# A change to a kernel

A Trainium2 kernel in Tile. Each change is traced through the code before it is run; then its result is given, and at the end why.

## The inputs

From the reference program:

~~~python
D_MODEL = 1024
BATCH = 1
SEQ = 1024
DEPTH = 1
N_MIXERS = 2
N_A_LAYERS = (DEPTH + N_MIXERS - 1) // N_MIXERS
N_B_LAYERS = DEPTH // N_MIXERS
A_HEADS = D_MODEL // 128
A_HEAD_DIM = 128
A_V_DIM = 128
Q_RANK = 256
KV_RANK = 256
IDX_HEADS = 8
IDX_DIM = 64
TOPK_MAX = 256
Q_BLOCK = 128
A_IN = Q_RANK + KV_RANK + IDX_DIM + IDX_HEADS
NUM_BUCKETS = 32
MAX_DISTANCE = 128
G_HEADS = 4
G_KD = D_MODEL // 2
G_VD = D_MODEL
G_DK = G_KD // G_HEADS
G_DV = G_VD // G_HEADS
G_RANK = 16
GATE_TAU = 16.0
CHUNK = 64
B_IN = 2 * G_KD + 2 * G_VD + G_RANK
D_FF = 2816
CONV_WIDTH = 3
EPS = 1e-6
kernel_name = "hybrid_dsa_gla_convffn"
_drawn_inputs = setup_inputs
def setup_inputs(seed: int = 0) -> dict:
    key = jax.random.key(seed)
    ks = iter(jax.random.split(key, 40))
    f32 = jnp.float32
    def w(shape, fan_in):
        return jax.random.normal(next(ks), shape, f32) * fan_in ** -0.5
    def gain(shape):
        return 1.0 + 0.05 * jax.random.normal(next(ks), shape, f32)
    def small(shape, s=0.02):
        return s * jax.random.normal(next(ks), shape, f32)
    nA, nB = N_A_LAYERS, N_B_LAYERS
    return {
        "x": jax.random.normal(next(ks), (BATCH, SEQ, D_MODEL), f32),
        "c": jax.random.normal(next(ks), (BATCH, D_MODEL), f32),
        "rel_bias": small((NUM_BUCKETS, A_HEADS), 0.2),
        "a_w_in": w((nA, D_MODEL, A_IN), D_MODEL),
        "a_g_cq": gain((nA, Q_RANK)),
        "a_g_ckv": gain((nA, KV_RANK)),
        "a_w_uq": w((nA, Q_RANK, A_HEADS * A_HEAD_DIM), Q_RANK),
        "a_w_uk": w((nA, A_HEADS, A_HEAD_DIM, KV_RANK), A_HEAD_DIM),
        "a_w_uv": w((nA, A_HEADS, KV_RANK, A_V_DIM), KV_RANK),
        "a_w_qi": w((nA, Q_RANK, IDX_HEADS * IDX_DIM), Q_RANK),
        "a_w_o": w((nA, A_HEADS * A_V_DIM, D_MODEL), A_HEADS * A_V_DIM),
        "b_w_in": w((nB, D_MODEL, B_IN), D_MODEL),
        "b_w_g2": w((nB, G_RANK, G_KD), G_RANK),
        "b_b_g": small((nB, G_KD)),
        "b_g_norm": gain((nB, G_VD)),
        "b_w_o": w((nB, G_VD, D_MODEL), G_VD),
        "ada_w": w((DEPTH, D_MODEL, 6 * D_MODEL), D_MODEL),
        "ada_b": small((DEPTH, 6 * D_MODEL)),
        "g_mix": gain((DEPTH, D_MODEL)),
        "g_ffn": gain((DEPTH, D_MODEL)),
        "f_w_in": w((DEPTH, D_MODEL, 2 * D_FF), D_MODEL),
        "f_conv_w": w((DEPTH, CONV_WIDTH, D_FF), CONV_WIDTH),
        "f_conv_b": small((DEPTH, D_FF)),
        "f_w_out": w((DEPTH, D_FF, D_MODEL), D_FF),
        "g_final": gain((D_MODEL,)),
    }
def setup_inputs(seed=0):
    import zlib
    import numpy as np
    out = dict(_drawn_inputs(seed))
    spreads = {}
    factors = {'rel_bias': 4.442, 'a_g_cq': 4.461, 'a_g_ckv': 3.092, 'g_mix': 3.35, 'f_conv_b': 6.658}
    for name, (base, spread) in spreads.items():
        noise = np.random.default_rng([zlib.crc32(name.encode()), seed]).standard_normal(out[name].shape)
        drawn = base * np.exp(spread * noise) if base else spread * noise
        out[name] = __import__('jax').numpy.asarray(drawn.astype(out[name].dtype))
    for name, factor in factors.items():
        out[name] = (out[name] * factor).astype(out[name].dtype)
    return out
~~~

## The kernel

This version passes the check below. Parts that the changes do not touch are left out, as marked.

~~~python
import heapq
import math
from contextlib import ExitStack
import numpy as np
import concourse.bass as bass
import concourse.tile as tile
from concourse import mybir
F = mybir.dt.float32
R = mybir.dt.float32r
U = mybir.dt.uint32
BF = mybir.dt.bfloat16
AF = mybir.ActivationFunctionType
OP = mybir.AluOpType
T, D, P = 1024, 1024, 128
NT, KD = T // P, D // P
H, HD, RANK = 8, 128, 256
IH, ID = 8, 64
A_IN = 584
NSEL = 256
DFF = 2816
NF = DFF // P
EPS = 1e-6
MASKED = -1.0e30
# ... lines 24 to 35 stand in the diff
D_LAG = 3
APART = 5
END_DVE = {(1, 0), (1, 1), (3, 0), (3, 1), (5, 0), (5, 1), (7, 1)}
END_LATER = (0.6, 1.9, 0.9, 1.4)
LOAD_AT = (3, 3)
FO_AT = (2, 4, 7)
def body(ctx, tc, a):
    nc = tc.nc
    pe, act, dve, pool = nc.tensor, nc.scalar, nc.vector, nc.gpsimd
    const = ctx.enter_context(tc.tile_pool(name="const", bufs=1))
# ... lines 46 to 52 stand in the diff
        return big_pool.tile(shape, dt, name=name, tag="big")
    def slot(shape, dt, name):
# ... lines 55 to 60 stand in the diff
        return const.tile([P, n], dt, name=name, tag=name, bufs=bufs)
    def split(dst_h, dst_l, src, low):
        act.copy(dst_h, src)
        low.tensor_tensor(dst_l, src, dst_h.bitcast(F), op=OP.subtract)
    def three(out, lh, ll, rh, rl, first, last):
        pe.matmul(out, lh, rh, start=first, stop=False)
        pe.matmul(out, lh, rl, start=False, stop=False)
        pe.matmul(out, ll, rh, start=False, stop=last)
    def pipelined(units, order):
        depth = max(lag for _, lag in order)
        for r in range(len(units) + depth):
# ... lines 72 to 78 stand in the diff
    gmix = small[:, 56:64]
    gffn = small[:, 64:72]
    gcq = small[:, 72:74]
    gckv = small[:, 74:76]
    convw = small[:, 76:142]
# ... lines 84 to 89 stand in the diff
    def mis(n, dt=F):
        o = misc_end[0]
        misc_end[0] = o + n
        v = misc[:, o:o + n]
        return v if dt == F else v.bitcast(dt)
    tri = mis(P)
    ones = const.tile([P, P], F, name="ones")
    pool.memset(ones, 1.0)
    mhalf = col(1, "mhalf")
    pool.memset(mhalf, -0.5)
    cond = col(8, "cond")
    act.activation(cond, c_t, AF.Silu)
    def ada_load(m, k):
# ... lines 103 to 115 stand in the diff
        dve.tensor_tensor(out, ps[:, 0:8], adab[:, m * 8:(m + 1) * 8], op=OP.add)
        return out
    def ada_row(acc, m, name):
        row = slot([P, 1024], F, name)
        nc.sync.dma_start(row, bass.AP(tensor=a["ada_b"].tensor, offset=a["ada_b"].offset + m * D,
                                       ap=[[0, P], [1, D]]))
        ps = bank2("adar")
        for j in range(2):
            pe.matmul(ps[:, j * 512:(j + 1) * 512], ones, acc[:, j * 512:(j + 1) * 512], start=True, stop=True)
        dve.tensor_tensor(row, ps, row, op=OP.add)
        return row
    def ada_all(m):
        acc = slot([P, 1024], F, f"acc{m}")
        for k in range(KD):
            ada_step(acc, ada_load(m, k), k)
        return acc
    ada = {}
    def ada_piece(m, k):
        if k == 0:
            ada[m] = slot([P, 1024], F, f"acc{m}")
        ada_step(ada[m], ada_load(m, k), k)
    def rstd(ss, n, width, name):
        t = cyc(width, name, 4)
        dve.tensor_scalar(t, ss, 1.0 / n, EPS, op0=OP.mult, op1=OP.add)
        r = cyc(width, name + "r", 4)
        pool.tensor_tensor(r, t, mhalf.to_broadcast([P, width]), op=OP.pow)
        return r
    def bc(cols):
        return cols[:, :, None].to_broadcast([P, cols.shape[-1], P])
    def norm(src):
        ss = cyc(1, "ss", 4)
        xn = slot([P, 1024], F, "xn")
        act.activation(xn, src, AF.Square, accum_out=ss)
# ... lines 149 to 162 stand in the diff
        nc.sync.dma_start(x_in[t], a["x"][t * P:(t + 1) * P, :])
    def to_ht(t):
        ps = bank2("xt")
        for k in range(KD):
            pe.transpose(ps[:, k * P:(k + 1) * P], xns[t][:, k * P:(k + 1) * P], ident)
# ... lines 168 to 188 stand in the diff
    win_h = big([P, KD, A_IN], R, "win_h")
    win_l = big([P, KD, A_IN], R, "win_l")
    for k in range(KD):
        act.activation(win_h[:, k], win[k], AF.Copy, scale=a_m[:, k:k + 1])
        dve.scalar_tensor_tensor(win_l[:, k], win[k], a_m[:, k:k + 1], win_h[:, k].bitcast(F),
                                 op0=OP.mult, op1=OP.subtract)
    acc_sh = slot([P, 1024], F, "acc0")
    sh_row = slot([P, A_IN], F, "shrow")
    def shift_row():
        sh_m = ada_cols(acc_sh, 0, "sh_m")
        part = slot([P, A_IN], F, "part")
        for k in range(KD):
# ... lines 201 to 206 left out
        ps = bank2("shr")
# ... lines 208 to 211 left out
    cq_h, cq_l, ck_h, ck_l = {}, {}, {}, {}
    ki_h = slot([P, 1024], R, "kih")
    ki_l = slot([P, 1024], R, "kil")
    w_abs = mis(NT * IH).rearrange("p (t h) -> p t h", t=NT)
    w_sgn = mis(NT * IH).rearrange("p (t h) -> p t h", t=NT)
    c_w = (IH ** -0.5) * (ID ** -0.5)
    ps_a, cn_a = {}, {}
    def a_mm(t):
        h_h, h_l = hts[t]
        ps_a[t] = ps = bank2("win")
        for o0, c0, n in ((0, 0, 256), (512, 256, 328)):
            for k in range(KD):
                three(ps[:, o0:o0 + n], h_h[:, k], h_l[:, k], win_h[:, k, c0:c0 + n], win_l[:, k, c0:c0 + n],
                      k == 0, k == KD - 1)
    raws = {}
    def a_raw(t):
        ps = ps_a[t]
# ... lines 229 to 235 left out
    def a_norm(t):
# ... lines 237 to 243 left out
        rs = rstd(ss, RANK, 2, "rc")
# ... lines 245 to 253 left out
    def a_ct(t):
        cn = cn_a[t]
        hf, o = divmod(t, 4)
# ... lines 257 to 259 left out
        pt = bank2("ct")
# ... lines 261 to 266 left out
        sl = slice(o * P, (o + 1) * P)
# ... lines 268 to 272 left out
    def load_w2(src, c0, name):
        w = slot([P, 2, 512], F, name)
        nc.sync.dma_start(w, src.rearrange("(k p) n -> p k n", p=P)[:, :, c0:c0 + 512])
        wh = slot([P, 2, 512], R, name + "h")
        wl = slot([P, 2, 512], R, name + "l")
        split(wh, wl, w, pool)
        return wh, wl
    w_now = {}
    def prep(key):
        name, g = key
        w_now[key] = load_w2(a[name], g * 512, f"{name}{g}")
    wq = []
    def early():
        wq.extend(load_w2(a["a_w_qi"], 0, "wqi"))
        prep(("w_uv", 0))
        prep(("w_uv", 1))
    ada_w0 = [ada_load(0, k) for k in range(KD)]
    for t in range(4, NT):
        load_x(t)
# ... lines 292 to 312 stand in the diff
    part = shift_row()
    to_ht(5)
    a_in(6)
    a_mm(4)
    a_raw(3)
    shift_row2(part)
    to_ht(6)
    a_in(7)
    a_norm(0)
    a_mm(5)
    a_norm(1)
    to_ht(7)
# ... lines 325 to 327 left out
    a_mm(6)
# ... lines 329 to 334 left out
    a_mm(7)
    a_ct(3)
    a_norm(5)
    a_raw(6)
    kt = big([P, H, T], F, "kt")
    vv = big([P, NT, H * HD], F, "vv")
# ... lines 341 to 389 stand in the diff
                three(o, wq_h[:, k, j * P:(j + 1) * P], wq_l[:, k, j * P:(j + 1) * P],
                      cq_h[hf][:, k, t0:], cq_l[hf][:, k, t0:], k == 0, k == 1)
            v = slice(hf * 512 + t0, hf * 512 + 512)
            act.copy(ta[0:64, v], o[0:64])
# ... lines 394 to 399 stand in the diff
    a_raw(7)
    a_ct(5)
    run_fill()
    a_norm(7)
    run_fill()
    a_ct(6)
# ... lines 406 to 441 stand in the diff
        cand = mis(m, U)
        stepb = mis(m, U)
        cnt = mis(m)
        room = mis(m)
        eq = slot([P, 1024], F, "eq")
        cum = slot([P, 1024], F, "cum")
        def count(op, lim):
            for i, t in enumerate(tiles):
                n = (t + 1) * P
                s = lim if isinstance(lim, float) else lim[:, i:i + 1]
                dve.tensor_scalar(eq[:, :n], score[t][:, :n], s, 0.0, op0=op, op1=OP.add,
                                  accum_out=cnt[:, i:i + 1])
        count(OP.is_ge, 0.0)
        dve.tensor_scalar(b.bitcast(I32), cnt, float(NSEL), -1.0, op0=OP.is_ge, op1=OP.add)
        for bit in range(30, -1, -1):
            dve.tensor_scalar(cand, b, 1 << bit, None, op0=OP.bitwise_xor)
            count(OP.is_ge, cand.bitcast(F))
# ... lines 459 to 461 left out
        count(OP.is_gt, lim)
        dve.tensor_scalar(room, cnt, -1.0, float(NSEL), op0=OP.mult, op1=OP.add)
        for i, t in enumerate(tiles):
            n = (t + 1) * P
            sc = score[t][:, :n]
            dve.tensor_scalar(eq[:, :n], sc, lim[:, i:i + 1], None, op0=OP.is_equal)
            dve.tensor_tensor_scan(cum[:, :n], eq[:, :n], eq[:, :n], 0.0, op0=OP.add, op1=OP.bypass)
            dve.scalar_tensor_tensor(eq[:, :n], cum[:, :n], room[:, i:i + 1], eq[:, :n],
# ... lines 470 to 477 stand in the diff
        for i, t in enumerate(tiles):
            bn = mis(6)
            dve.bn_stats(bn, score[t][:, :256])
            dve.bn_aggr(mv[:, i], bn)
        sd = mis(m)
        pool.tensor_scalar(sd, mv[:, :, 1], 1e-30, None, op0=OP.add)
        pool.tensor_tensor(sd, sd, half.to_broadcast([P, m]), op=OP.pow)
        pt = mis(2 * m).rearrange("p (two m) -> p two m", two=2)
        lo = mis(2 * m).rearrange("p (two m) -> p two m", two=2)
        hi = mis(2 * m).rearrange("p (two m) -> p two m", two=2)
        thr, cnt = pt[:, 0], pt[:, 1]
        t1 = mis(m)
        nthr = mis(m)
        t2 = mis(m)
        mge = mis(m, U)
        mlt = mis(m, U)
# ... lines 494 to 501 left out
        def count(out, share=False):
            if share:
                dve.tensor_scalar(nthr, thr, -1.0, None, op0=OP.mult)
                for i, t in enumerate(tiles):
                    if t in ON_ACT:
                        n = (t + 1) * P
                        jk = slot([P, 1024], F, "jk")
                        act.activation(jk[:, :n], score[t][:, :n], AF.Sign, bias=nthr[:, i:i + 1],
                                       accum_out=out[:, i:i + 1])
            for i, t in enumerate(tiles):
                n = (t + 1) * P
                if not (share and t in ON_ACT):
                    dve.tensor_scalar(junks[i % 2][:, :n], score[t][:, :n], thr[:, i:i + 1], 0.0, op0=OP.is_ge, op1=OP.add,
                                      accum_out=out[:, i:i + 1])
                    yield
            if share:
                for i, t in enumerate(tiles):
                    if t in ON_ACT:
                        n = (t + 1) * P
                        dve.tensor_scalar(out[:, i:i + 1], out[:, i:i + 1], 0.5, n / 2.0, op0=OP.mult, op1=OP.add)
# ... lines 522 to 551 left out
        best = mis(8 * m).rearrange("p (m e) -> p m e", e=8)
        for i, t in enumerate(tiles):
            n = (t + 1) * P
            pen = slot([P, 1024], F, "pen")
            act.activation(pen[:, :n], score[t][:, :n], AF.Relu, scale=steep[:, i:i + 1], bias=t2[:, i:i + 1])
            dve.scalar_tensor_tensor(pen[:, :n], score[t][:, :n], sg[:, i:i + 1], pen[:, :n],
# ... lines 558 to 560 left out
        j8s = [mis(8), mis(8)]
        for i in range(m):
            j8 = j8s[i % 2]
            dve.scalar_tensor_tensor(j8, iota8, rank[:, i:i + 1], best[:, i], op0=OP.is_equal, op1=OP.mult,
                                     accum_out=thr[:, i:i + 1])
        dve.tensor_tensor(thr, thr, sg, op=OP.mult)
        yield from count(cnt)
        bad = mis(m)
# ... lines 569 to 577 stand in the diff
            exact(tiles, thr)
        for i, t in enumerate(tiles):
            n = (t + 1) * P
# ... lines 581 to 606 stand in the diff
        if t < 2:
            if t == 1:
                pool.tensor_copy(mn[:, :, :P], nb[:, :, :P])
            j0 = 0 if t == 0 else P
            pool.tensor_tensor(mn[:, :, j0:j0 + P], nb[:, :, P:], tri[:, None, :].to_broadcast([P, 4, P]), op=OP.add)
# ... lines 612 to 671 stand in the diff
        far = n - nn
        st = {}
        def qk():
            pl = bank2("l")
            for c0 in range(0, n, 512):
                w = min(512, n - c0)
                pe.matmul(pl[:, c0:c0 + w], qt[h][:, t * P:(t + 1) * P], kt[:, h, c0:c0 + w], start=True, stop=True)
            mn = mns[t, h // 4][:, h % 4]
            lg = slot([P, 1024], F, "lg")
            st["lg"] = lg
            mx = cyc(2, "mx", 4)
            dve.tensor_tensor_reduce(out=lg[:, far:n], in0=pl[:, far:n], in1=mn[:, :nn], scale=-1.0, scalar=3.0e38,
                                     op0=OP.add, op1=OP.min, accum_out=mx[:, 0:1])
            m = mx[:, 0:1]
            if far:
                dve.tensor_tensor_reduce(out=lg[:, :far], in0=pl[:, :far], in1=score[t][:, :far], scale=-1.0,
                                         scalar=mx[:, 0:1], op0=OP.add, op1=OP.min, accum_out=mx[:, 1:2])
                m = mx[:, 1:2]
            if h == 0:
                rsum_t[t] = cyc(H, "rsum", 4)
            act.activation(lg[:, :n], lg[:, :n], AF.Exp, bias=m, scale=-1.0, accum_out=rsum_t[t][:, h:h + 1])
        def tr():
            lg = st["lg"]
            pt = bank2("pt")
            for k in range(t + 1):
                pe.transpose(pt[:, k * P:(k + 1) * P], lg[:, k * P:(k + 1) * P], ident)
# ... lines 698 to 717 stand in the diff
    def prep_wo(gt_m):
        k = len(wo)
        w = slot([P, 1024], F, f"wo{k}")
        nc.sync.dma_start(w, a["w_o"][k * P:(k + 1) * P, :])
        pool.tensor_tensor(w, w, gt_m, op=OP.mult)
        wh = slot([P, 1024], R, f"woh{k}")
        wl = slot([P, 1024], R, f"wol{k}")
        split(wh, wl, w, pool)
        wo.append((wh, wl))
    side = {}
    def at(r, f):
        side.setdefault(r, []).append(f)
    r = ADA_AT
    for m, nm in ((2, "gt_m"), (3, "sh_f"), (4, "sc_f"), (5, "gt_f")):
        for k in range(KD):
            at(int(r), lambda m=m, k=k: ada_piece(m, k))
            r += ADA_STEP
        done = ada_row if m in (2, 5) else ada_cols
        at(int(r) + 3, lambda m=m, nm=nm, done=done: ada.__setitem__(nm, done(ada[m], m, nm)))
    for r in WO_AT:
        at(r, lambda: prep_wo(ada["gt_m"]))
    for t in range(NT):
# ... lines 740 to 749 stand in the diff
    dve.scalar_tensor_tensor(a_f, ada["sc_f"], 1.0, gffn, op0=OP.add, op1=OP.mult)
    ada["a_f"] = a_f
    sh_f = ada["sh_f"]
    x1 = {}
# ... lines 754 to 759 left out
    def w0(t):
        if t == 0:
            load_xr(0)
        if t + 1 < NT:
            load_xr(t + 1)
        pt = bank2("ot")
        for k in range(KD):
            pe.transpose(pt[:, k * P:(k + 1) * P], o_sb[t][:, k], ident)
# ... lines 768 to 773 left out
        ps = bank2("wo")
# ... lines 775 to 787 left out
    def w2a(t, halves):
        hf, o = divmod(t, 4)
        hm[t] = g = slot([P, KD, P], F, f"hm{t}")
        for k in range(KD):
            pe.transpose(halves[k // 4][:, k % 4], xn1[t][:, k * P:(k + 1) * P], ident)
        for i in range(2):
            ks = slice(4 * i, 4 * i + 4)
            dve.tensor_tensor(g[:, ks], halves[i], bc(ada["a_f"][:, ks]), op=OP.mult)
        dve.tensor_tensor(g, g, bc(sh_f), op=OP.add)
    def w2b(t):
        hf, o = divmod(t, 4)
        g = hm[t]
        plain, other = ("b11", "s4") if hf == 0 else ("b22", "s3")
        sl = slice(o * P, (o + 1) * P)
# ... lines 802 to 808 left out
        pool.tensor_tensor(plo, base, ph.bitcast(F), op=OP.subtract)
        pool.tensor_tensor(olo, diff, oh.bitcast(F), op=OP.subtract)
# ... lines 811 to 826 left out
    def prep_sum(c, i):
        b0, b1, op, _ = prods[i]
# ... lines 829 to 845 left out
    def prep_down(c):
        w = fo[c][0]
        wh = slot([P, 1024], R, f"foh{c}")
        wl = slot([P, 1024], R, f"fol{c}")
        split(wh, wl, w, pool)
        fo[c] = wh, wl
    ut, vt, st, gs, bank_of = {}, {}, {}, {}, {}
    def bank(name):
        return banks.tile([P, 512], F, name=name, tag="bk")
    def product(c, i):
        bank_of[c, i] = ps = bank(f"m{i}")
        w = pair[c, i]
        rh, rl = comb[prods[i][3]][:2]
# ... lines 859 to 861 left out
    def after(c, i):
# ... lines 863 to 889 left out
        elif i == 6:
            v = vt[c]
            dve.tensor_tensor(v[:, hi_t], m, v[:, hi_t], op=OP.add)
            def gate():
# ... lines 894 to 897 left out
                def low():
# ... lines 899 to 904 left out
        ps = bank("dn")
# ... lines 906 to 920 left out
    def square(t, j):
        if j == 0:
            fin[t] = slot([P, 1024], F, "y"), slot([P, 1024], F, "sq"), cyc(2, "ss2", 4), cyc(2, "rc", 4), cyc(2, "rcr", 4)
        y, sq, ss, m, _ = fin[t]
# ... lines 925 to 928 left out
    def finish(t):
        y, _, ss, m, rs = fin[t]
        pool.tensor_scalar(m[:, 0:1], ss[:, 0:1], ss[:, 1:2], EPS, op0=OP.add, op1=OP.add)
        pool.tensor_tensor(rs[:, 0:1], m[:, 0:1], mhalf, op=OP.pow)
        def scale():
            whole = t < NT - 1
            for js in [slice(0, D)] if whole else [slice(0, 512), slice(512, D)]:
                if (t, js.stop // 512 - 1) in END_DVE:
                    dve.scalar_tensor_tensor(y[:, js], x1[t][:, js], rs[:, 0:1], gfin[:, js], op0=OP.mult, op1=OP.mult)
                else:
                    act.activation(y[:, js], y[:, js], AF.Copy, scale=rs[:, 0:1])
                (nc.sync if whole or js.start else nc.scalar).dma_start(a["out"][t * P:(t + 1) * P, js], y[:, js])
        later(END_LATER[2 + t % 2], scale)
    comb_big(("b11", "s4"))
    comb_big(("b22", "s3"))
    for r in range(NT):
        w0(r)
        if r == NT - 2:
            load_up(0, 1)
        if r == NT - 1:
            ring = slot([P, 2, 4, P], F, "ring")
            prep_split(0, 0)
            prep_sum(0, 1)
            prep_split(0, 1)
# ... lines 953 to 960 stand in the diff
    banks = ctx.enter_context(tc.tile_pool(name="banks", bufs=8, space=bass.MemoryType.PSUM))
    def two_banks():
        return [bank("xt").rearrange("p (k t) -> p k t", k=4) for _ in range(2)]
    sums = {}
    terms = {"s1": (0, 4), "s7": (4, 4), "s6": (0, 0)}
    def sum_tile(nm, o):
        if o == 0:
            sums[nm] = [slot([P, 2, 512], F, f"{nm}s{i}") for i in range(2)]
        sl = slice(o * P, (o + 1) * P)
        x, y = terms[nm]
        for i in range(2):
            dve.tensor_tensor(sums[nm][i][:, :, sl], hm[o][:, x + 2 * i:x + 2 * i + 2],
                              hm[4 + o][:, y + 2 * i:y + 2 * i + 2], op=OP.add)
    def sum_split(nm):
        h, lo = [], []
        for i in range(2):
            h.append(slot([P, 2, 512], R, f"{nm}h{i}"))
# ... lines 978 to 1029 left out
    plan.sort(key=lambda e: e[:2])
    def run_plan(now):
        while plan and plan[0][0] <= now:
            _, _, f, arg = plan.pop(0)
            f(*arg)
    def steps(p):
# ... lines 1036 to 1048 left out
    for p, (c, i) in enumerate(seq):
# ... lines 1050 to 1052 left out
        want = (7 * (c - 1) + i - D_LAG + 1) * 16 // 7
        if c == NF - 1:
            want = min(want, (NF - 2) * 2 * NT)
# ... lines 1056 to 1060 left out
    nc.sync.dma_start(gfin, bass.AP(tensor=a["g_final"].tensor, offset=a["g_final"].offset, ap=[[0, P], [1, D]]))
# ... lines 1062 to 1067 left out
    for t in range(NT):
# ... lines 1069 to 1073 left out
    while events:
        clock[0] = max(clock[0], events[0][0])
        heapq.heappop(events)[2]()
def _constants():
    dist = 255 - np.arange(384)
    n = np.maximum(dist, 0)
    ratio = np.log(np.maximum(n, 1).astype(np.float32) / np.float32(16)) / np.float32(math.log(8.0))
    large = np.minimum(16 + (ratio * 16).astype(np.int32), 31)
    bucket = np.where(n < 16, n, large)
# ... lines 1083 to 1089 stand in the diff
    lo, hi = np.full(n.shape, -6.0), np.full(n.shape, 6.0)
    erf = np.vectorize(math.erf)
    for _ in range(50):
        mid = (lo + hi) / 2
        above = 0.5 * (1 - erf(mid / math.sqrt(2.0))) * n > NSEL
        lo, hi = np.where(above, mid, lo), np.where(above, hi, mid)
    d = n * np.exp(-lo * lo / 2) / math.sqrt(2 * math.pi)
    return lo.astype(np.float32), d.astype(np.float32)
def _arrays(i):
    c = np.ascontiguousarray
    def cols(v, n):
        return v.reshape(n, P).T
    small = np.concatenate([
# ... lines 1103 to 1109 stand in the diff
        "w_uq": i["a_w_uq"][0],
        "w_ukt": i["a_w_uk"][0].transpose(2, 0, 1).reshape(RANK, H * HD),
        "w_uv": i["a_w_uv"][0].transpose(1, 0, 2).reshape(RANK, H * HD),
        "w_o": i["a_w_o"][0],
        "f_w_in": i["f_w_in"][0].reshape(KD, P, 2, NF, P).transpose(3, 1, 2, 0, 4).reshape(NF, P, 2, KD * P),
# ... lines 1115 to 1118 left out
def kernel(**inputs):
    import concourse.bacc as bacc
    from concourse.bass_utils import run_bass_kernel_spmd
    arrays = _arrays({k: np.asarray(v) for k, v in inputs.items()})
    nc = bacc.Bacc("TRN2", target_bir_lowering=False, num_devices=1)
    aps = {k: nc.dram_tensor(f"in_{k}", v.shape, mybir.dt.from_np(v.dtype), kind="ExternalInput").ap()
           for k, v in arrays.items()}
    aps["out"] = nc.dram_tensor("out_0", (T, D), F, kind="ExternalOutput").ap()
# ... lines 1127 to 1130 left out
~~~

## The check

Each version is built for the chip and then run in the instruction-level simulator with its race detector on. The run must end, and the outputs must be finite and agree with the reference within bounds. A version can fail by a data race, a semaphore race, a deadlock, NaN or inf, wrong values, a read of memory that it has not written, or a refusal by the build. The simulator fills memory that was never written with NaN and refuses most reads of bytes that still belong to an earlier tile. Tile gives a tile its slot at its first write; tiles of one tag take their slots in the order in which the code first writes them, while other ready work may be reordered; a deadlock over slots is found when the kernel is built.

## Change 1, to the kernel above

~~~diff
--- before.py
+++ after.py
@@ -24,12 +24,19 @@
 NEAR = 2 * P
 NSLOT = 35
 PASSES = 5
-FILL_B = (20, 40)
+FILL_A = 4
+FILL_1 = (16, 19, 22, 25)
+FILL_2 = (0, 3, 6)
+SPLIT = 6
+SH_POOL = 0
+HT_POOL = ()
+LAGS = ((0, 0), (1, 2), (2, 3), (3, 4))
+STEPS_D = (0, 2, 4, 6, 8, 10, 12, 14, 16, 18)
 STEEP = 2.0 ** 26
-TOPK_STEPS = 44
-ADA_AT, ADA_STEP = 2, 1.1
-ON_ACT = (5, 7)
-WO_AT = (18, 30, 38, 41, 44, 46, 48, 49)
+TOPK_STEPS = 20
+ADA_AT, ADA_STEP = 14, 0.9
+ON_ACT = (4, 5, 7)
+WO_AT = (28, 34, 38, 41, 44, 46, 48, 49)
 I32 = mybir.dt.int32
 LATER = (1.5, 3.0, 1.5)
 LEAD = 2
@@ -46,7 +53,6 @@
     big_pool = ctx.enter_context(tc.tile_pool(name="big", bufs=2))
     slots = ctx.enter_context(tc.tile_pool(name="slots", bufs=NSLOT))
     dram = ctx.enter_context(tc.tile_pool(name="dram", bufs=1, space=bass.MemoryType.DRAM))
-    ctx.enter_context(tc.manual_schedule())
     psum_ctx = ctx.enter_context(ExitStack())
     psum = psum_ctx.enter_context(tc.tile_pool(name="psum", bufs=4, space=bass.MemoryType.PSUM))
     def big(shape, dt, name):
@@ -55,6 +61,8 @@
         return slots.tile(shape, dt, name=name, tag="slot")
     def bank2(name):
         return psum.tile([P, 1024], F, name=name, tag="ps")
+    def bank1(name):
+        return bank2(name)[:, :512]
     def col(n, name, dt=F):
         return const.tile([P, n], dt, name=name)
     def cyc(n, name, bufs, dt=F):
@@ -72,7 +80,7 @@
             for s, lag in order:
                 if 0 <= r - lag < len(units):
                     units[r - lag][s]()
-    small = const.tile([P, 8 + 48 + 16 + 4 + 22 * 4 + 6 + 8], F, name="small")
+    small = const.tile([P, 8 + 48 + 16 + 4 + 22 * 4 + 6 + 8 + 6], F, name="small")
     nc.sync.dma_start(small, a["small"])
     c_t = small[:, 0:8]
     adab = small[:, 8:56]
@@ -84,6 +92,7 @@
     convb = small[:, 142:164]
     zval = small[:, 164:170]
     iota8 = small[:, 170:178]
+    dens = small[:, 178:184]
     ident = const.tile([P, P], F, name="ident")
     nc.sync.dma_start(ident, a["ident"])
     misc, misc_end = slot([P, 1024], F, "misc"), [0]
@@ -103,13 +112,13 @@
         w = slot([P, 1024], F, f"ada{m}_{k}")
         nc.sync.dma_start(w, a["ada_w"][k * P:(k + 1) * P, m * D:(m + 1) * D])
         return w
-    def ada_step(acc, w, k):
+    def ada_step(acc, w, k, dve=dve):
         if k == 0:
             dve.tensor_scalar(acc, w, cond[:, 0:1], None, op0=OP.mult)
         else:
             dve.scalar_tensor_tensor(acc, w, cond[:, k:k + 1], acc, op0=OP.mult, op1=OP.add)
     def ada_cols(acc, m, name):
-        ps = bank2("adac")
+        ps = bank1("adac")
         for k in range(KD):
             pe.matmul(ps[:, k:k + 1], acc[:, k * P:(k + 1) * P], ones[:, 0:1], start=True, stop=True)
         out = col(8, name)
@@ -149,14 +158,6 @@
         rs = rstd(ss, D, 1, "rx")
         dve.tensor_scalar(xn, src, rs, None, op0=OP.mult)
         return xn
-    def modulate_t(xn, amul, shift, out_h, out_l, low):
-        ps = bank2("xt")
-        for k in range(KD):
-            pe.transpose(ps[:, k * P:(k + 1) * P], xn[:, k * P:(k + 1) * P], ident)
-        t = slot([P, KD, P], F, "ht")
-        dve.tensor_tensor(t, ps.rearrange("p (k t) -> p k t", k=KD), bc(amul), op=OP.mult)
-        dve.tensor_tensor(t, t, bc(shift), op=OP.add)
-        split(out_h, out_l, t, low)
     x_in, xns, hts = {}, {}, {}
     def load_x(t):
         x_in[t] = slot([P, 1024], F, f"x{t}")
@@ -168,21 +169,23 @@
         hts[t] = slot([P, KD, P], R, "h_h"), slot([P, KD, P], R, "h_l")
         split(*hts[t], ps.rearrange("p (k t) -> p k t", k=KD), dve)
     load_x(0)
-    load_x(1)
     acc_sc = slot([P, 1024], F, "acc1")
-    ada_w = [ada_load(1, k) for k in range(KD)]
+    ada_w = []
+    for k in range(KD):
+        ada_w.append(ada_load(1, k))
+        if k == KD // 2:
+            load_x(1)
     win = [slot([P, A_IN], F, f"win{k}") for k in range(KD)]
     for k in range(KD):
         nc.sync.dma_start(win[k], a["a_w_in"][k * P:(k + 1) * P, :])
-    nc.sync.dma_start(tri, a["tri"])
     load_x(2)
     load_x(3)
+    nc.sync.dma_start(tri, a["tri"])
     xns[0] = norm(x_in[0])
-    xns[1] = norm(x_in[1])
-    to_ht(0)
-    to_ht(1)
     for k in range(KD):
         ada_step(acc_sc, ada_w[k], k)
+    to_ht(0)
+    xns[1] = norm(x_in[1])
     sc_m = ada_cols(acc_sc, 1, "sc_m")
     a_m = col(8, "a_m")
     dve.scalar_tensor_tensor(a_m, sc_m, 1.0, gmix, op0=OP.add, op1=OP.mult)
@@ -292,21 +295,22 @@
     def a_in(t):
         if t < NT:
             xns[t] = norm(x_in[t])
+    to_ht(1)
+    a_mm(0)
     a_in(2)
     a_in(3)
-    a_mm(0)
     to_ht(2)
     a_mm(1)
     a_raw(0)
     to_ht(3)
     for k in range(KD // 2):
-        ada_step(acc_sh, ada_w0[k], k)
+        ada_step(acc_sh, ada_w0[k], k, pool if k < SH_POOL else dve)
     a_in(4)
     a_mm(2)
     a_raw(1)
     to_ht(4)
     for k in range(KD // 2, KD):
-        ada_step(acc_sh, ada_w0[k], k)
+        ada_step(acc_sh, ada_w0[k], k, pool if k < SH_POOL else dve)
     a_in(5)
     a_mm(3)
     a_raw(2)
@@ -341,49 +345,49 @@
     wq_h, wq_l = wq
     def unit_kq(name, g, h, dst, ch, cl, scale):
         wh, wl = w_now[name, g]
-        ps = bank2("kp")
         for hf in range(2):
+            ps = bank1("kp")
             for k in range(2):
-                three(ps[:, hf * 512:(hf + 1) * 512], wh[:, k, h * P:(h + 1) * P], wl[:, k, h * P:(h + 1) * P],
+                three(ps, wh[:, k, h * P:(h + 1) * P], wl[:, k, h * P:(h + 1) * P],
                       ch[hf][:, k], cl[hf][:, k], k == 0, k == 1)
-        if scale:
-            act.activation(dst, ps, AF.Copy, scale=scale)
-        else:
-            act.copy(dst, ps)
+            half_t = dst[:, hf * 512:(hf + 1) * 512]
+            if scale:
+                act.activation(half_t, ps, AF.Copy, scale=scale)
+            else:
+                act.copy(half_t, ps)
     def unit_v(g, t):
         wh, wl = w_now["w_uv", g]
-        ps = bank2("vp")
-        for j in range(2):
-            hf, o = divmod(t + j, 4)
+        for u in (t, t + 1):
+            ps = bank1("vp")
+            hf, o = divmod(u, 4)
             for k in range(2):
                 sl = slice(o * P, (o + 1) * P)
-                three(ps[:, j * 512:(j + 1) * 512], ck_h[hf][:, k, sl], ck_l[hf][:, k, sl],
-                      wh[:, k], wl[:, k], k == 0, k == 1)
-        act.copy(vv[:, t:t + 2, g * 512:(g + 1) * 512], ps.rearrange("p (j n) -> p j n", j=2))
+                three(ps, ck_h[hf][:, k, sl], ck_l[hf][:, k, sl], wh[:, k], wl[:, k], k == 0, k == 1)
+            act.copy(vv[:, u, g * 512:(g + 1) * 512], ps)
+    qt = {}
     fill = []
     for t0 in (0, 4):
         for g in range(2):
             for t in (t0, t0 + 2):
                 fill.append((("w_uv", g), lambda g=g, t=t: unit_v(g, t)))
-    qt = {}
-    def unit_q(g, h):
-        unit_kq("w_uq", g, h, qt[4 * g + h], cq_h, cq_l, HD ** -0.5)
     for g in range(2):
         for h in range(4):
             fill.append((("w_ukt", g), lambda g=g, h=h: unit_kq("w_ukt", g, h, kt[:, 4 * g + h], ck_h, ck_l, None)))
-            fill.append((("w_uq", g), lambda g=g, h=h: unit_q(g, h)))
-    keys = [("w_uv", 0), ("w_uv", 1), ("w_ukt", 0), ("w_uq", 0), ("w_ukt", 1), ("w_uq", 1)]
+    for g in range(2):
+        for h in range(4):
+            fill.append((("w_uq", g), lambda g=g, h=h: unit_kq("w_uq", g, h, qt[4 * g + h], cq_h, cq_l, HD ** -0.5)))
+    keys = [("w_uv", 0), ("w_uv", 1), ("w_ukt", 0), ("w_ukt", 1), ("w_uq", 0), ("w_uq", 1)]
     def run_fill():
         key, f = fill.pop(0)
         f()
         i = keys.index(key)
-        if all(k != key for k, _ in fill) and i + 2 < len(keys):
-            prep(keys[i + 2])
+        if all(k != key for k, _ in fill) and i + 3 < len(keys):
+            prep(keys[i + 3])
     qi = [slot([P, 1024], R, f"qi{h}") for h in range(IH)]
     def q_idx(hf):
         t0 = 256 if hf == 0 else 0
         for j in range(4):
-            ps = bank2("qi")
+            ps = bank1("qi")
             ta, tb = qi[2 * j], qi[2 * j + 1]
             o = ps[:, t0:512]
             for k in range(2):
@@ -394,6 +398,16 @@
             act.copy(tb[64:128, v], o[64:128])
             dve.tensor_tensor(ta[64:128, v], o[0:64], ta[0:64, v].bitcast(F), op=OP.subtract)
             dve.tensor_tensor(tb[0:64, v], o[64:128], tb[64:128, v].bitcast(F), op=OP.subtract)
+    relb = slot([32, H], F, "relb")
+    nc.sync.dma_start(relb, a["rel_bias"])
+    oneh = slot([32, 384], F, "oneh")
+    nc.sync.dma_start(oneh, a["onehot"])
+    ps = bank1("rb")
+    pe.matmul(ps[0:H, 0:384], relb, oneh, start=True, stop=True)
+    line = slot([H, 384], F, "line")
+    act.copy(line, ps[0:H, 0:384])
+    skew = dram.tile([H, P, 384], F, name="skew")
+    nc.sync.dma_start(skew, line[:, None, :].to_broadcast([H, P, 384]))
     a_ct(4)
     q_idx(0)
     a_norm(6)
@@ -406,36 +420,31 @@
     run_fill()
     a_ct(7)
     run_fill()
+    prep(("w_ukt", 0))
     q_idx(1)
     order = slot([P, 1024], F, "order")
     nc.sync.dma_start(order, bass.AP(tensor=a["order"].tensor, offset=a["order"].offset, ap=[[0, P], [1, T]]))
     score = {}
-    for t in range(2, NT):
-        score[t] = slot([P, 1024], F, f"score{t}")
-    nu = 0
-    for t in range(2, NT):
+    def b_unit(t, h):
         n = (t + 1) * P
         n2 = max(n - 512, 256) if n > 512 else 0
         sc = score[t]
-        for h in range(IH):
-            ps = bank2("ix")
-            q = qi[h][:, t * P:(t + 1) * P]
-            for c0, w in ((0, min(n, 512)), (512, n2)):
-                if w:
-                    pe.matmul(ps[:, c0:c0 + w], q, ki_h[:, c0:c0 + w], start=True, stop=False)
-                    pe.matmul(ps[:, c0:c0 + w], q, ki_l[:, c0:c0 + w], start=False, stop=True)
-            rl = slot([P, 1024], F, "rl")
-            act.activation(rl[:, :n], ps[:, :n], AF.Relu, scale=w_abs[:, t, h:h + 1])
-            if h == 0:
-                dve.scalar_tensor_tensor(sc[:, :n], rl[:, :n], w_sgn[:, t, h:h + 1], order[:, :n],
-                                         op0=OP.mult, op1=OP.add)
-            else:
-                dve.scalar_tensor_tensor(sc[:, :n], rl[:, :n], w_sgn[:, t, h:h + 1], sc[:, :n],
-                                         op0=OP.mult, op1=OP.add)
-            nu += 1
-            if nu in FILL_B:
-                run_fill()
-        dve.tensor_tensor(sc[:, t * P:n], sc[:, t * P:n], tri, op=OP.add)
+        ps = bank2("ix")
+        q = qi[h][:, t * P:(t + 1) * P]
+        for c0, w in ((0, min(n, 512)), (512, n2)):
+            if w:
+                pe.matmul(ps[:, c0:c0 + w], q, ki_h[:, c0:c0 + w], start=True, stop=False)
+                pe.matmul(ps[:, c0:c0 + w], q, ki_l[:, c0:c0 + w], start=False, stop=True)
+        rl = slot([P, 1024], F, "rl")
+        act.activation(rl[:, :n], ps[:, :n], AF.Relu, scale=w_abs[:, t, h:h + 1])
+        dve.scalar_tensor_tensor(sc[:, :n], rl[:, :n], w_sgn[:, t, h:h + 1], (sc if h else order)[:, :n],
+                                 op0=OP.mult, op1=OP.add)
+        if h == IH - 1:
+            dve.tensor_tensor(sc[:, t * P:n], sc[:, t * P:n], tri, op=OP.add)
+    def b_pair(t):
+        score[t] = slot([P, 1024], F, f"score{t}")
+        score[t + 1] = slot([P, 1024], F, f"score{t + 1}")
+        return [lambda h=h, u=u: b_unit(u, h) for h in range(IH) for u in (t, t + 1)]
     def exact(tiles, thr):
         m = len(tiles)
         b = mis(m, U)
@@ -470,8 +479,11 @@
                                      op0=OP.is_le, op1=OP.mult)
             dve.scalar_tensor_tensor(sc, sc, lim[:, i:i + 1], eq[:, :n], op0=OP.is_gt, op1=OP.add)
         dve.memset(thr, 0.5)
+    small_end = []
     def topk(tiles, passes):
         m = len(tiles)
+        small_end.append(misc_end[0])
+        misc_end[0] = small_end[0]
         z = zval[:, tiles[0] - 2:tiles[0] - 2 + m]
         mean = mis(m * 2)
         mv = mean.rearrange("p (m two) -> p m two", two=2)
@@ -569,9 +581,9 @@
         dve.tensor_scalar(bad, cnt, float(NSEL), None, op0=OP.not_equal)
         bads = mis(1)
         dve.tensor_reduce(out=bads, in_=bad, axis=mybir.AxisListType.X, op=OP.add)
-        tot = const.tile([1, 1], F, name="tk_tot")
+        tot = const.tile([1, 1], F, name="tk_tot", tag="tk_tot")
         pool.tensor_reduce(out=tot, in_=bads, axis=mybir.AxisListType.C, op=OP.add)
-        toti = const.tile([1, 1], I32, name="tk_toti")
+        toti = const.tile([1, 1], I32, name="tk_toti", tag="tk_toti")
         dve.tensor_copy(toti, tot)
         some = dve.value_load(toti[0:1, 0:1], min_val=0, max_val=P * m)
         with tc.If(some != 0):
@@ -581,26 +593,15 @@
             dve.tensor_scalar(score[t][:, :n], score[t][:, :n], thr[:, i:i + 1], MASKED, op0=OP.is_lt, op1=OP.mult)
     half = col(1, "half")
     pool.memset(half, 0.5)
-    dens = mis(6)
-    nc.sync.dma_start(dens, a["dens"])
-    relb = slot([32, H], F, "relb")
-    nc.sync.dma_start(relb, a["rel_bias"])
-    oneh = slot([32, 384], F, "oneh")
-    nc.sync.dma_start(oneh, a["onehot"])
-    ps = bank2("rb")
-    pe.matmul(ps[0:H, 0:384], relb, oneh, start=True, stop=True)
-    line = slot([H, 384], F, "line")
-    act.copy(line, ps[0:H, 0:384])
-    skew = dram.tile([H, P, 384], F, name="skew")
-    nc.sync.dma_start(skew, line[:, None, :].to_broadcast([H, P, 384]))
-    near = [slot([P, 4, NEAR], F, f"near{i}") for i in range(2)]
-    for i in range(2):
-        nc.sync.dma_start(near[i], bass.AP(tensor=skew.tensor, offset=skew.offset + 4 * i * P * 384 + 127,
-                                           ap=[[383, P], [P * 384, 4], [1, NEAR]]))
     o_sb = {}
     po_t = {}
     rsum_t = {}
-    mns = {}
+    mns, near = {}, []
+    def load_near():
+        for i in range(2):
+            near.append(slot([P, 4, NEAR], F, f"near{i}"))
+            nc.sync.dma_start(near[i], bass.AP(tensor=skew.tensor, offset=skew.offset + 4 * i * P * 384 + 127,
+                                               ap=[[383, P], [P * 384, 4], [1, NEAR]]))
     def make_mn(t, i):
         mns[t, i] = mn = slot([P, 4, NEAR], F, "mn")
         nb = near[i]
@@ -612,60 +613,79 @@
         else:
             n = (t + 1) * P
             pool.tensor_tensor(mn, nb, score[t][:, None, n - NEAR:n].to_broadcast([P, 4, NEAR]), op=OP.add)
-    def small_d(t, h):
-        n = (t + 1) * P
+    def small_d(h):
         st = {}
+        at = ((0, 0, P), (1, P, 2 * P))
         def qk():
             st["ps"] = ps = bank2("sm")
-            pe.matmul(ps[:, 0:n], qt[h][:, t * P:n], kt[:, h, 0:n], start=True, stop=True)
+            for t, c0, n in at:
+                pe.matmul(ps[:, c0:c0 + n], qt[h][:, t * P:t * P + P], kt[:, h, 0:n], start=True, stop=True)
             st["lg"] = lg = slot([P, 1024], F, "lg")
             mx = cyc(2, "mx", 4)
-            dve.tensor_tensor_reduce(out=lg[:, :n], in0=ps[:, :n], in1=mns[t, h // 4][:, h % 4, :n], scale=-1.0,
-                                     scalar=3.0e38, op0=OP.add, op1=OP.min, accum_out=mx[:, 0:1])
-            rs = cyc(2, "rsm", 4)
-            act.activation(lg[:, :n], lg[:, :n], AF.Exp, bias=mx[:, 0:1], scale=-1.0, accum_out=rs[:, 0:1])
-            st["rs"] = rs
+            st["rs"] = rs = cyc(4, "rsm", 4)
+            for t, c0, n in at:
+                dve.tensor_tensor_reduce(out=lg[:, c0:c0 + n], in0=ps[:, c0:c0 + n],
+                                         in1=mns[t, h // 4][:, h % 4, :n], scale=-1.0,
+                                         scalar=3.0e38, op0=OP.add, op1=OP.min, accum_out=mx[:, t:t + 1])
+            for t, c0, n in at:
+                act.activation(lg[:, c0:c0 + n], lg[:, c0:c0 + n], AF.Exp, bias=mx[:, t:t + 1], scale=-1.0,
+                               accum_out=rs[:, t:t + 1])
             if h == 0:
-                o_sb[t] = slot([P, H, HD], F, f"o{t}")
+                for t in range(2):
+                    o_sb[t] = slot([P, H, HD], F, f"o{t}")
         def tr():
-            for k in range(t + 1):
+            for k in range(3):
                 pe.transpose(st["ps"][:, 512 + k * P:512 + (k + 1) * P], st["lg"][:, k * P:(k + 1) * P], ident)
-            act.copy(st["lg"][:, 512:512 + n], st["ps"][:, 512:512 + n])
-            dve.reciprocal(st["rs"][:, 1:2], st["rs"][:, 0:1])
+            act.copy(st["lg"][:, 512:896], st["ps"][:, 512:896])
+            dve.reciprocal(st["rs"][:, 2:4], st["rs"][:, 0:2])
         def pv():
-            po = st["ps"][:, 0:HD]
-            for k in range(t + 1):
-                pe.matmul(po, st["lg"][:, 512 + k * P:512 + (k + 1) * P], vv[:, k, h * HD:(h + 1) * HD],
-                          start=k == 0, stop=k == t)
-            act.activation(o_sb[t][:, h], po, AF.Copy, scale=st["rs"][:, 1:2])
+            for t, c0, n in at:
+                po = st["ps"][:, t * P:t * P + HD]
+                for k in range(t + 1):
+                    pe.matmul(po, st["lg"][:, 512 + c0 + k * P:512 + c0 + (k + 1) * P],
+                              vv[:, k, h * HD:(h + 1) * HD], start=k == 0, stop=k == t)
+                act.activation(o_sb[t][:, h], po, AF.Copy, scale=st["rs"][:, 2 + t:3 + t])
         return qk, tr, pv
-    for h in range(H):
-        qt[h] = slot([P, T], F, f"q{h}")
-    while len(fill) > 2 * H:
-        run_fill()
-    for t in range(2):
-        for i in range(2):
-            make_mn(t, i)
-    work = []
-    smalls = [[small_d(t, h) for t in range(2)] for h in range(H)]
+    def interleave(work, gen, steps, first=0):
+        done = 0
+        for i, f in enumerate(work):
+            f()
+            while gen is not None and done < (i + 1 - first) * steps / (len(work) - first):
+                done += 1
+                if next(gen, 0) == 0:
+                    gen = None
+        return gen
+    def drain(gen):
+        if gen is not None:
+            for _ in gen:
+                pass
+    smalls = [small_d(h) for h in range(H)]
     def emit(h, stage):
-        return [smalls[h][t][stage] for t in range(2)] if 0 <= h < H else []
-    for h in range(H + 2):
-        work += emit(h - 2, 2)
+        return [smalls[h][stage]] if 0 <= h < H else []
+    def with_fills(work, at):
+        out = []
+        for i, f in enumerate(work):
+            out += [f] + [run_fill] * at.count(i)
+        return out
+    for f in with_fills(b_pair(2) + b_pair(4), FILL_1):
+        f()
+    search = topk(tuple(range(2, SPLIT)), PASSES)
+    work = with_fills(b_pair(6), FILL_2)
+    nfill = 16 - FILL_A - len(FILL_1) - len(FILL_2)
+    def make_small():
+        for h in range(H):
+            qt[h] = slot([P, T], F, f"q{h}")
+        load_near()
+        for t in range(2):
+            for i in range(2):
+                make_mn(t, i)
+    work += [run_fill] * nfill + [make_small]
+    for h in range(H + 3):
         work += [run_fill] * (h < H)
         work += emit(h - 1, 0)
-        work += [run_fill] * (h < H)
-        work += emit(h - 1, 1)
-    search = topk(tuple(range(2, NT)), PASSES)
-    steps = TOPK_STEPS
-    done = 0
-    for i, _ in enumerate(search):
-        want = min(len(work), (i + 1) * len(work) // steps)
-        while done < want:
-            work[done]()
-            done += 1
-    for f in work[done:]:
-        f()
+        work += emit(h - 2, 1)
+        work += emit(h - 3, 2)
+    drain(interleave(work, search, TOPK_STEPS))
     def stages_d(t, h):
         n = (t + 1) * P
         nn = min(n, NEAR)
@@ -698,20 +718,21 @@
             st["p"] = slot([P, 1024], F, "ptb")
             act.copy(st["p"][:, :n], pt[:, :n])
         def pv():
-            if h == 0:
-                po_t[t] = bank2("o")
-            po = po_t[t]
+            if h % 4 == 0:
+                po_t[t, h // 4] = bank1("o")
+            po = po_t[t, h // 4][:, h % 4 * HD:(h % 4 + 1) * HD]
             for k in range(t + 1):
-                pe.matmul(po[:, h * HD:(h + 1) * HD], st["p"][:, k * P:(k + 1) * P], vv[:, k, h * HD:(h + 1) * HD],
+                pe.matmul(po, st["p"][:, k * P:(k + 1) * P], vv[:, k, h * HD:(h + 1) * HD],
                           start=k == 0, stop=k == t)
         def fin():
-            if h == H - 1:
-                po = po_t[t]
-                rinv = cyc(H, "rinv", 2)
-                dve.reciprocal(rinv, rsum_t[t])
+            if h == 0:
                 o_sb[t] = slot([P, H, HD], F, f"o{t}")
-                dve.tensor_tensor(o_sb[t], po.rearrange("p (h v) -> p h v", h=H),
-                                  rinv[:, :, None].to_broadcast([P, H, HD]), op=OP.mult)
+            if h % 4 == 3:
+                h4 = slice(h - 3, h + 1)
+                rinv = cyc(4, "rinv", 4)
+                dve.reciprocal(rinv, rsum_t[t][:, h4])
+                dve.tensor_tensor(o_sb[t][:, h4], po_t[t, h // 4].rearrange("p (h v) -> p h v", h=4),
+                                  rinv[:, :, None].to_broadcast([P, 4, HD]), op=OP.mult)
         return [qk, tr, pv, fin]
     units = [stages_d(t, h) for t in range(2, NT) for h in range(H)]
     wo = []
@@ -740,10 +761,17 @@
         for i in range(2):
             if t >= 2:
                 at(max(0, 8 * (t - 2) + 4 * i - 6), lambda t=t, i=i: make_mn(t, i))
-    for r in range(len(units) + 3):
+    search = topk(tuple(range(SPLIT, NT)), PASSES)
+    for r in range(len(units) + LAGS[-1][1]):
+        if search is not None and r in STEPS_D:
+            for _ in range(STEPS_D.count(r)):
+                next(search, 0)
+        if r == max(STEPS_D) + 1:
+            drain(search)
+            search = None
         for f in side.get(r, []):
             f()
-        for s, lag in ((0, 0), (1, 1), (2, 2), (3, 3)):
+        for s, lag in LAGS:
             if 0 <= r - lag < len(units):
                 units[r - lag][s]()
     a_f = col(8, "a_f")
@@ -953,8 +981,7 @@
         if r >= 1:
             w1(r - 1)
         if r >= 2:
-            pt = bank2("xt").rearrange("p (i k t) -> p i k t", i=2, k=4)
-            w2a(r - 2, [pt[:, 0], pt[:, 1]])
+            w2a(r - 2, [bank1("xt").rearrange("p (k t) -> p k t", k=4) for _ in range(2)])
             w2b(r - 2)
     w1(NT - 1)
     psum_ctx.close()
@@ -1083,7 +1110,7 @@
     hot = (np.arange(32)[:, None] == bucket[None, :]).astype(np.float32)
     hot[31] -= 1.0
     tri = np.where(np.arange(P)[None, :] > np.arange(P)[:, None], MASKED, 0.0).astype(np.float32)
-    return {"ident": np.eye(P, dtype=np.float32), "tri": tri, "onehot": hot, "dens": _quantiles()[1],
+    return {"ident": np.eye(P, dtype=np.float32), "tri": tri, "onehot": hot,
             "order": (-1.2e-38 * (1 + np.arange(T))).astype(np.float32)}
 def _quantiles():
     n = (np.arange(2, NT)[None, :] * P + np.arange(P)[:, None] + 1).astype(np.float64)
@@ -1103,7 +1130,7 @@
         cols(i["c"][0], 8), cols(i["ada_b"][0], 48), cols(i["g_mix"][0], 8), cols(i["g_ffn"][0], 8),
         cols(i["a_g_cq"][0], 2), cols(i["a_g_ckv"][0], 2),
         cols(i["f_conv_w"][0].reshape(-1), 3 * NF), cols(i["f_conv_b"][0], NF), _quantiles()[0],
-        np.tile(np.arange(8, dtype=np.float32), (P, 1))], axis=1)
+        np.tile(np.arange(8, dtype=np.float32), (P, 1)), _quantiles()[1]], axis=1)
     arrays = {
         "x": i["x"][0], "small": small, "ada_w": i["ada_w"][0], "ada_b": i["ada_b"][0],
         "rel_bias": i["rel_bias"], "a_w_in": i["a_w_in"][0], "a_w_qi": i["a_w_qi"][0],
~~~

### Trace

1. The diff, in its order:
 - Constants: schedule lists, `SPLIT = 6`, `LAGS`, `STEPS_D`, `ON_ACT = (4, 5, 7)`, `ADA_AT`, `WO_AT`.
 - `tc.manual_schedule()` is removed. `bank1` is the first 512 columns of a `ps` tile.
 - `small` grows to 184 columns. `dens` becomes a slice of it, and `modulate_t` goes.
 - Loads and norms at the head are reordered; `to_ht(1)` and `a_mm(0)` move. `ada_step` takes an engine.
 - `unit_kq`, `unit_v`, `q_idx` use one bank. The fill order changes, and `prep` runs three keys ahead.
 - `relb`, `oneh`, `line`, `skew` move up. `near` loads later.
 - Score work becomes `b_unit`/`b_pair`. `topk` runs twice and rewinds `misc_end`.
 - `small_d` joins tiles 0 and 1. `po_t` and `fin` work per four heads.
 - `w2a` takes two `bank1` tiles. The host packs `dens` into `small`.

2. `small`: 8+48+16+4+88+6+8+6 = 184. `dens = small[:, 178:184]`. The host appends `_quantiles()[1]`, shape [128, 6], last, after 178 columns, so the DMA writes those bytes under that name. The printed code has no other use of `a["dens"]`. How `topk` slices `dens` is left out; `z` is sliced from `tiles[0] - 2`.

3. Without the manual schedule, Tile may reorder ready work, but it derives semaphores from the accesses. Slots of one tag still follow code order. The question is then whether code order ever needs a 36th slot or a fifth PSUM tile.

4. Fills: four calls stand before `q_idx(1)`, matching `FILL_A`. They are `w_uv` units on tiles 0 to 3. `FILL_1` runs indices 4 to 7 after `a_ct(7)`, so both halves of `ck` exist. Index 5 ends `w_uv` 0 and preps `w_ukt` 1; index 7 preps `w_uq` 0. `w_ukt` 0 is prepped by hand. `FILL_2` runs 8 to 10, then `nfill` = 16-4-4-3 = 5 runs 11 to 15, with index 11 prepping `w_uq` 1. `make_small` creates `qt` before index 16, the first `w_uq` unit. Eight further `run_fill` calls empty the list at 24. Every key is prepared before use.

5. Slots around `b_pair(4)`, with each `cq`/`ck` half taken as one slot (those lines are left out): `misc` 1, `ki` 2, `qi` 8, `cq`/`ck` 8, `order` 1, scores 4, weights up to 7 during a prep: 31, and `rl` makes 32. In `b_pair(6)`: 1+2+8+8+1, six scores, six weights is 32; two `junks`, if slots, and `rl` give 35. Is that one too many with `jk`? No: `rl` is read directly after its write, so `jk` and `rl` never overlap in code order. After unit 1 `order` and `qi[0]` have had their last readers. The bound is met, tight only at the second unit.

6. Later in that work list: at the write of `q7`, `misc` 1, weights 2, `cq` 4, scores 6, `near` 2, `mns` 2, `qt` 8, `o` 2, `lg` 2, and `junks`, if slots, 2 make 31, with `pen` 32. Indices 11 to 15 have ended `ck`, and `qi` and `ki` are dead, so nothing exceeds 35.

7. `small_d` on PSUM: `qk(h)` comes at h+1, `tr` at h+2, `pv` at h+3. Three `sm` tiles are live at `qk`; a fill meets two and takes one. Four suffice. `rsm` likewise has three live of 4 buffers. Columns: scores occupy 0:128 and 128:384 in bank 0; transposes occupy 512:896 in bank 1. `pv` for t=0 reads `lg` 512:640; for t=1 it reads 640:768 and 768:896, matching blocks 1 and 2.

8. Does a second `start` spoil an open group? `pv` t=0 is one complete matmul at columns 0:128. Then t=1 starts at 128:256 and accumulates once. The Trainium skill (PSUM) says `first_mm` clears written bits in the whole bank but not the data; the t=0 group is already complete, so its sum survives. The ACT read of t=0 beside the t=1 matmul shares a bank; Tile serialises same-bank pairs of two engines within a tensor.

9. Stage D with `LAGS`: `po` for heads 0 to 3 is written in rounds 3 to 6. In round 7 `pv` of unit 4 starts the next `po` before `fin` of unit 3 reads the old one. That is two `po` plus one passing `pl` or `pt`; four buffers hold. Within one `po`, heads take disjoint 128 columns, each group closed before the next starts. `rinv` has width 4, `rsum_t[t][:, h4]` matches, and `o_sb[t]` is created at `fin` of h=0, before its first write at h=3.

10. The second search: `make_mn(6, 0)` runs at round 32-6 = 26 and `qk` for t=6 at 32, but `drain` runs at round max(`STEPS_D`)+1 = 19. Scores 6 and 7 are therefore masked earlier in code order. Tiles 2 to 5 are masked by the first search, drained before stage D.

11. Does the `misc_end` rewind overwrite live data? `small_end[0]` is recorded at the first generator step, after `tri`, `w_abs`, `w_sgn`. The second search starts only after the first has drained, and overlapping slices of one tile are tracked. m is 4, then 2, below the earlier 6, so the columns fit. `tk_tot` and `tk_toti` each have their own tag with one buffer, which both calls use; the second write of `tk_toti` waits for the first `value_load`.

12. Stage D slots. Round 14: scores 5, `o` 3, `mns` 3, `qt` 8, `near` 2, `misc` 1, `lg` 3, `ptb` 2, search 3 if `junks` are slots, `ada` 2 make 32. Round 38 at `prep_wo`: `wo` 4+3, `qt` 8, `o` 6, scores 2, `near` 2, `mns` 2, `lg` 2, `ptb` 1, `gt_m` 1, acc 1 make 32. Afterwards `qt` heads retire one by one. `ada` m=2 finishes at round 24, before `WO_AT` 28; m=5 at 45 of 52 rounds.

13. Remaining edits. `SH_POOL = 0` keeps DVE everywhere. `relb` and `oneh` are DMA-written before the matmul, and `skew` is written long before `load_near`, through the same AP as before. `b_unit` starts each score from `order` at h=0, then itself; `tri` is added at h=7. `w2a` halves have shape [P, 4, 128]. No GpSimd operand lands in PSUM. At the head, `tri` is written before `w_abs` and the others join `misc`.

14. The riskiest new access is slot demand in `b_pair(6)` with the first search interleaved; it closes because `rl` and `jk` are consumed at once and `order` dies after two units. The residual doubt sits in the left-out lines of `topk` being called twice. The forecast is a pass.

Verdict before the run: it passes the check (chance of passing: 80 in 100).

### Result

The version passed the check.

## Why change 1 passed

A near version read memory that it had not written, or went out of bounds:

~~~text
RuntimeError: Attempt to read data for psum tensor o_2721 (id: 155) accessed memory that's potentially conflicting with
  - kp_2221 (line 64, 
~~~

From that version to this one (the hunks that bear on the fault; 13 others are left out):

~~~diff
--- before.py
+++ after.py
@@ -717,6 +720,6 @@
         def pv():
             if h % 4 == 0:
-                po_t[t] = bank1("o")
-            po = po_t[t][:, h % 4 * HD:(h % 4 + 1) * HD]
+                po_t[t, h // 4] = bank1("o")
+            po = po_t[t, h // 4][:, h % 4 * HD:(h % 4 + 1) * HD]
             for k in range(t + 1):
                 pe.matmul(po, st["p"][:, k * P:(k + 1) * P], vv[:, k, h * HD:(h + 1) * HD],
@@ -729,5 +732,5 @@
                 rinv = cyc(4, "rinv", 4)
                 dve.reciprocal(rinv, rsum_t[t][:, h4])
-                dve.tensor_tensor(o_sb[t][:, h4], po_t[t].rearrange("p (h v) -> p h v", h=4),
+                dve.tensor_tensor(o_sb[t][:, h4], po_t[t, h // 4].rearrange("p (h v) -> p h v", h=4),
                                   rinv[:, :, None].to_broadcast([P, 4, HD]), op=OP.mult)
         return [qk, tr, pv, fin]
~~~

The passing kernel could most easily have broken at the handover between two halves of heads in stage D. With `LAGS = ((0, 0), (1, 2), (2, 3), (3, 4))`, round 7 runs `pv` of unit 4 (h=4), which creates the tile for heads 4 to 7, and only then `fin` of unit 3 (h=3), which reads heads 0 to 3. `po_t[t, h // 4]` keeps both: `pv` writes key (2, 1), `fin` reads key (2, 0), whose four 128-column blocks were written in rounds 3 to 6.

The near version stored `po_t[t] = bank1("o")`. Its lags are not printed; with the one-round gap between `pv` and `fin` that both the first kernel and the passing one have, the two calls again share a round, `pv` first. The new tile replaced the old one, and `fin` read all 512 columns of a tile of which only 0:128 had been written. Columns 128:512 could then still hold an earlier tile's bytes. That fits the message, which names a read of `o_2721` against `kp_2221`; it does not print the columns.

The deciding rule, that the simulator refuses most reads of bytes still belonging to an earlier tile, comes from the message and the check. The passing `LAGS` still put `pv` and `fin` one round apart, with `pv` called first, so the key is what protects.

On a chip. No chip run of this version is shown, and a pass in the simulator leaves that open.

The trace in hindsight. The forecast was right. Step 9 decided it: it found that in round 7 `pv` of unit 4 "starts the next `po` before `fin` of unit 3 reads the old one", exactly the overlap on which the near version failed. It then counted buffers and did not quote the key `po_t[t, h // 4]` that lets `fin` still reach the old tile; step 14 ranked slot demand above it. One count in step 12 is off, on the safe side: at round 38 it takes `near` as 2, but `near[0]` has its last reader in `make_mn(7, 0)` at round 34, so that sum is 31, not 32. Other recounts agree: 184 columns, 24 fills, the slot sums of 32 in step 5, rounds 24 and 45 of 52. Steps 5 and 6 rested on left-out lines for `cq`/`ck` and `junks`, and step 2 on the slicing of `dens`; the pass settles the doubt over calling `topk` twice in the simulator, on its inputs.

To carry over. When an accumulator tile is split into parts inside a software pipeline, list writer and reader stages by round and check that the dictionary key separates a part still to be read from one already started.
